# A change to a kernel

A Trainium2 kernel in raw Bass. Each change is traced through the code before it is run; then its result is given, and at the end why.

## The inputs

From the reference program:

~~~python
D_MODEL = 1024
BATCH = 1
SEQ = 512
DEPTH = 2
GRID_W = 64
CTX_LEN = 256
N_MIXERS = 4
HEAD_DIM = 64
ATTN_SCALE = HEAD_DIM ** -0.5
ROPE_THETA = 10000.0
NORM_EPS = 1e-6
Q_BLOCK = 128
N_MOD = 6
DA_HEADS = D_MODEL // (2 * HEAD_DIM)
NA_HEADS = D_MODEL // HEAD_DIM
NA_ROWS_MAX = 8
NA_COLS = 16
LRU_WIDTH = D_MODEL
LRU_BLOCK = 256
LRU_BLOCKS = LRU_WIDTH // LRU_BLOCK
LRU_CONV = 4
LRU_C = 8.0
GQA_Q_HEADS = D_MODEL // HEAD_DIM
GQA_KV_HEADS = GQA_Q_HEADS // 4
D_FF = 4 * D_MODEL
N_META = 16
BLOCK = 128
WINDOW = 128
RET_HEADS = 8
RET_QK_DIM = D_MODEL // 16
RET_V_DIM = D_MODEL // 8
ATT_Q_HEADS = 8
ATT_KV_HEADS = 2
ATT_GROUP = ATT_Q_HEADS // ATT_KV_HEADS
ATT_HEAD_DIM = D_MODEL // 16
ROPE_DIM = ATT_HEAD_DIM // 4
ROPE_THETA_2 = 500000.0
XPOS_THETA = 10000.0
D_FF_2 = 4 * D_MODEL
EPS = 1e-6
NEG_INF = -1e30
RET_QK = RET_HEADS * RET_QK_DIM
RET_V = RET_HEADS * RET_V_DIM
ATT_Q = ATT_Q_HEADS * ATT_HEAD_DIM
ATT_KV = ATT_KV_HEADS * ATT_HEAD_DIM
def setup_inputs(seed=0):
    out = dict(first_inputs(seed))
    for name, value in second_inputs(seed + 1).items():
        if name != "x":
            out[name + "_2"] = value
    return out
def setup_inputs(seed=0):
    import zlib
    import numpy as np
    out = dict(_drawn_inputs(seed))
    spreads = {}
    factors = {'norm1_g': 7.991,
     'a_q_norm_g': 8.0,
     'a_k_norm_g': 8.0,
     'a_lambda_q1': 4.96,
     'a_lambda_k1': 7.683,
     'a_lambda_q2': 4.882,
     'a_lambda_k2': 6.884,
     'a_subln_g': 3.7,
     'b_q_norm_g': 8.0,
     'b_k_norm_g': 8.0,
     'b_rpb': 23.563,
     'norm_mix_post_2': 7.536,
     'norm_ff_pre_2': 2.99,
     'norm_ff_post_2': 9.009,
     'attn_sink_2': 8.0}
    for name, (base, spread) in spreads.items():
        noise = np.random.default_rng([zlib.crc32(name.encode()), seed]).standard_normal(out[name].shape)
        drawn = base * np.exp(spread * noise) if base else spread * noise
        out[name] = jnp.asarray(drawn.astype(out[name].dtype))
    for name, factor in factors.items():
        out[name] = (out[name] * factor).astype(out[name].dtype)
    return out
~~~

## The kernel

This version passes the check below. Parts that the changes do not touch are left out, as marked.

~~~python
import itertools
from contextlib import ExitStack
import numpy as np
import concourse.bass as bass
from concourse import mybir
F32 = mybir.dt.float32
F32R = mybir.dt.float32r
ALU = mybir.AluOpType
ACT = mybir.ActivationFunctionType
AX = mybir.AxisListType.X
P = 128
D = 1024
KT = D // P
N_LAT, N_CTX, N_META = 512, 256, 16
N_ALL = N_LAT + N_CTX
N_HYB = N_META + N_LAT
HD = 64
SCALE = HD ** -0.5
EPS = 1e-6
GRID_W = 64
NEG = -1e30
# ... lines 22 to 26 left out
for _name, _n in (("c", 8), ("c_ctx", 8), ("norm1", 16), ("norm2", 16), ("b_mod", 96),
                  ("a_q", 1), ("a_k", 1), ("subln", 1), ("b_q", 1), ("b_k", 1),
                  ("mix_pre", 16), ("mix_post", 16), ("ff_pre", 16), ("ff_post", 16),
                  ("decay", 32), ("sink", 16)):
# ... lines 31 to 37 stand in the diff
        for s, (lo, hi) in enumerate(spans):
            odd = (hi - lo) % P
            for a, n in ([(lo, odd)] if odd else []) + [(a, P) for a in range(lo + odd, hi, P)]:
                self.tiles.append((s, a, n))
    def rows(self, span):
        return [(i, a, n) for i, (s, a, n) in enumerate(self.tiles) if s == span]
# ... lines 44 to 46 left out
    def then_inc(self, sem, value):
        return self
    def wait_ge(self, sem, value):
        return self
    def matmul(self, *a, **k):
        return self
    transpose = activation = tensor_tensor = tensor_scalar = scalar_tensor_tensor = matmul
    tensor_reduce = tensor_copy = reciprocal = memset = bn_stats = bn_aggr = dma_start = matmul
class Signals:
# ... lines 56 to 59 left out
    def tick(self, sem, *events, by=1):
        if sem not in self.sems:
            self.sems[sem] = self.new("s_" + sem)
        self.count[sem] = self.count.get(sem, 0) + by
        here = (self.sems[sem], self.count[sem])
        self.newest[sem.split("_")[0]] = here
        for event in events:
            self.place[event] = here
        return self.sems[sem], by
    def at(self, *event):
        return self.place.get(event, (None, 0))
# ... lines 71 to 76 left out
    def wait_ge(self, sem, value):
        if value > self.passed.get(id(sem), 0):
            self.passed[id(sem)] = value
            self.engine.wait_ge(sem, value)
# ... lines 81 to 93 left out
        self.reciprocal, self.memset = engine.reciprocal, engine.memset
# ... lines 95 to 106 left out
        self.pieces, self.due, self.share = [iter(p) for p in pieces], 0.0, total / calls
# ... lines 108 to 120 left out
def sweep(n, stages, fill):
    score, expo, turn_weights, values, scale_out, turn_out = stages
# ... lines 123 to 140 left out
def nothing(*i):
# ... lines 142 to 149 left out
def product_cost(tok, kt=KT):
    return sum(sum(cost_T(hi - lo, kt)) for lo, hi in tok.spans)
def program(nc, t):
    stack = ExitStack()
    with stack:
        base = nc.sbuf_base + (-nc.sbuf_base) % 64
        limit = nc.sbuf_top
        def sb(name, shape, dt, offset):
            size = int(np.prod(shape[1:])) * 4
            assert base + offset + size <= limit, (name, base + offset + size - limit)
            return nc.alloc_sbuf_tensor_at(name, shape, dt, offset=base + offset)
# ... lines 161 to 166 left out
        HB = KT * N_ALL * 4
# ... lines 168 to 170 left out
        o_lcl = o_scr + 6 * N_ALL * 4
# ... lines 172 to 175 left out
        X = sb("residual", [P, KT, N_META + N_ALL], F32, o_x)
        SCR = sb("scratch", [P, 6, N_ALL], F32, o_scr)
        con_at = [o_con]
        def con(name, cols):
            ap = sb(name, [P, cols], F32, con_at[0])
            con_at[0] += -(-cols * 4 // 32) * 32
            return ap
# ... lines 183 to 190 stand in the diff
        ROWS = con("mod_rows", 2 * P)[:, :]
        MOD = [con(f"mod{i}", 96) for i in range(2)]
        GS = con("gain_scale", 16)
        LOGD = con("log_decay", 32)
        LAMN = con("neg_lambda", 1)
# ... lines 196 to 200 left out
        HQ = con("query_scale", 2 * 48)
# ... lines 202 to 213 left out
        H_LO = sb("h_lo", [P, KT, N_ALL], F32R, o_h + HB)
        OT = sb("attn_out_T", [P, KT, N_ALL], F32, o_r)
        QK = [sb(f"qk{i}", [P, 4, N_ALL], F32, o_r + HB + i * 4 * N_ALL * 4) for i in range(2)]
        V = [sb(f"v{i}", [P, 6, 256], F32, o_r + HB + 8 * N_ALL * 4 + i * 6 * 256 * 4) for i in range(2)]
        HID = [sb(f"hidden_{n}", [P, KT, N_ALL], F32R, o_r + i * HB) for i, n in enumerate(("hi", "lo"))]
# ... lines 219 to 229 stand in the diff
        TAB = sb("hybrid_tables", [P, 4 * N_HYB + REL_W + 3 * P], F32, o_h + 2 * KT * HYB)
        OR = sb("retention_out_T", [P, KT, N_HYB], F32, o_r)
# ... lines 232 to 247 left out
        TMP = sb("hybrid_tmp", [P, 4, N_HYB], F32, o_lcl)
# ... lines 249 to 265 left out
        signals = Signals(lambda name: stack.enter_context(nc.semaphore(name)))
        tick, at, note = signals.tick, signals.at, signals.note
        OTHERS = ("pe", "act", "dve", "pool")
        ALL, LAT, HALVES = Tokens((0, N_LAT), (N_LAT, N_ALL)), Tokens((0, N_LAT)), Tokens((0, 256), (256, N_LAT))
        HYBRID, LATE = (Tokens((a, N_META + 256), (N_META + 256, N_HYB)) for a in (0, N_META))
        TURN = 3
# ... lines 272 to 278 stand in the diff
        def q_tokens(layer):
# ... lines 280 to 285 stand in the diff
            if qi == 4:
                return 0, N_META, [0], near_meta
# ... lines 288 to 319 left out
        def view_of(*job):
            return BANK[bank_of[job]]
        def tensor_program(e):
# ... lines 323 to 331 left out
            def take(*job):
                b = idle.pop(0)
                if holder[b] is not None:
                    e.wait_ge(*at("free", *holder[b]))
                holder[b] = job
                bank_of[job] = b
                return BANK[b]
            def close(*job):
                idle.append(bank_of[job])
# ... lines 341 to 498 left out
                def rows(k):
                    view = take("mod0", k)
                    e.wait_ge(*at("first", k))
                    e.wait_ge(*at("cs"))
                    for i in range(2):
                        for c in range(KT):
                            m = e.matmul(view[32 * (c % 4):32 * (c % 4) + 32, P * i:P * i + P], csp[:, c, :],
                                         FIRST[2 * k + i][:, c, :], start=(c < 4), stop=(c >= 4))
                    m.then_inc(*tick("pe_mod", ("modp0", k)))
                    return view
# ... lines 509 to 529 left out
            def project_heads(layer, g, w, ready):
# ... lines 531 to 550 left out
                before = None
                for hh in range(2):
                    for kind in range(2):
# ... lines 554 to 559 left out
                        before = (hh, kind)
# ... lines 561 to 583 left out
            def diff_units(g, fill):
                b = g % 2
                def score(i):
                    hh, qt = DIFF[i]
# ... lines 588 to 605 left out
                def expo(i):
                    for part in range(3 if DIFF[i][1] < 4 else 2):
                        close("s", 0, g, i, part)
                def turn_weights(i):
                    e.wait_ge(*at("w", 0, g, i))
                    for part, kts in enumerate((range(first_key(DIFF[i][1]) // P, 4), range(4, 6))):
                        if kts:
# ... lines 613 to 617 left out
                            m.then_inc(*tick("pe_turn", job))
                            close(*job)
                def values(i):
                    hh, qt = DIFF[i]
                    kts = range(first_key(qt) // P, 6)
                    view = take("o", 0, g, i)
                    e.wait_ge(*at("wt", 0, g, i))
                    e.wait_ge(*at("vd", 0, g, 2))
                    for k in kts:
                        m = e.matmul(view[:, 0:P], WT[:, P * k:P * k + P], V[b][:, k, P * hh:P * hh + P],
                                     start=(k == kts[0]), stop=(k == 5))
                    m.then_inc(*tick("pe_value", ("o", 0, g, i)))
                def turn_out(i):
                    close("o", 0, g, i)
                    view = take("ot", 0, g, i)
                    e.wait_ge(*at("out", 0, g, i))
                    e.transpose(view[:, 0:P], ON[i % 2], ident).then_inc(*tick("pe_value", ("ot", 0, g, i)))
                    close("ot", 0, g, i)
                sweep(len(DIFF), (score, expo, turn_weights, values, nothing, turn_out), fill)
                note("pe", "units", 0, g, "pe")
# ... lines 638 to 682 stand in the diff
                tok = q_tokens(layer)
                ready = normed(("n1", layer))
# ... lines 685 to 868 left out
                def turn_out(i):
                    pr, qi, sub = units[i]
                    _, nq, _, _ = geometry(qi)
                    if sub == 1:
                        view = take("ot", 2, layer, i)
                        e.wait_ge(*at("out", 2, layer, i))
                        e.transpose(view[:, 0:nq], AON[0:nq, qi, :], ident[0:nq, 0:nq]).then_inc(
                            *tick("pe_value", ("ot", 2, layer, i)))
                        close("ot", 2, layer, i)
# ... lines 878 to 914 left out
        def scalar_program(e):
# ... lines 916 to 994 left out
            def first_norm():
# ... lines 996 to 998 left out
                for k in range(KT):
                    if k > 2:
                        e.wait_ge(*at("sum", norm, k - 2))
                    to = SCR[:, 3 + k % 2, :] if k else SCR[:, 5, :]
# ... lines 1003 to 1022 left out
            def modulation(layer, m_from, m_to):
                for m0 in range(m_from, m_to, 2):
# ... lines 1025 to 1029 left out
                    e.activation(ROWS, view_of("mod", layer, m0)[:, 0:2 * P], ACT.Copy).then_inc(
                        *tick("act_mod", ("rows", layer, m0)))
                    yield 0.2
            def project_heads(layer, g, w):
# ... lines 1034 to 1036 left out
                before = False
                for hh in range(2):
                    for kind in range(2):
# ... lines 1040 to 1055 left out
                        before = True
                for part in range(3):
                    yield from product_N((w, 16 + 2 * g), 2)
                    job = ("v", layer, g, part)
# ... lines 1060 to 1067 stand in the diff
                for hh in range(2):
                    yield 2.0
            def diff_units(g, fill):
                b = g % 2
                def factor(i, j):
                    hh, qt = DIFF[i]
                    c = 48 * b + 8 * qt + 2 * hh + j
                    return HQ[:, c:c + 1]
                def expo(i):
                    e.wait_ge(*at("max", 0, g, i))
                    e.wait_ge(*(at("w", 0, g, i - 1) if i else at("w", 0, g - 1, 11)))
                    if DIFF[i][1] < 4:
                        for j in range(2):
                            job = ("s", 0, g, i, j)
                            e.activation(SCR[:, j, 0:N_LAT], view_of(*job), ACT.Exp, bias=small(i, 4 + j),
                                         scale=factor(i, j), accum_out=small(i, 6 + j)).then_inc(
                                *tick("act_attn", ("free", *job)))
                        job = ("s", 0, g, i, 2)
                        for j in range(2):
                            m = e.activation(SCR[:, j, N_LAT:N_ALL], view_of(*job)[:, 256 * j:256 * j + 256], ACT.Exp,
                                             bias=small(i, 4 + j), scale=factor(i, j), accum_out=small(i, 8 + j))
                        m.then_inc(*tick("act_attn", ("exp", 0, g, i), ("free", *job)))
                    else:
                        for j in range(2):
                            job = ("s", 0, g, i, j)
                            e.activation(SCR[:, j, N_LAT:N_ALL], view_of(*job)[:, 0:256], ACT.Exp, bias=small(i, 4 + j),
                                         scale=factor(i, j), accum_out=small(i, 6 + j)).then_inc(
                                *tick("act_attn", ("exp", 0, g, i), ("free", *job)))
                def turn_weights(i):
                    e.wait_ge(*(at("o", 0, g, i - 1) if i else at("o", 0, g - 1, 11)))
                    for part, (a, c) in enumerate(ALL.spans):
                        if a >= first_key(DIFF[i][1]):
                            job = ("t", 0, g, i, part)
                            e.wait_ge(*at(*job))
                            e.activation(WT[:, a:c], view_of(*job)[:, 0:c - a], ACT.Copy).then_inc(
                                *tick("act_attn", ("wt", 0, g, i), ("free", *job)))
                def values(i):
                    e.wait_ge(*at("o", 0, g, i))
                    e.wait_ge(*(at("rms", 0, g, i - 1) if i else at("rms", 0, g - 1, 11)))
                    e.activation(JUNK, view_of("o", 0, g, i)[:, 0:P], ACT.Square, accum_out=small(i, 14)).then_inc(
                        *tick("act_attn", ("rms", 0, g, i)))
                def turn_out(i):
                    hh, qt = DIFF[i]
                    k = 2 * g + hh
                    e.wait_ge(*at("ot", 0, g, i))
                    e.wait_ge(*at("subg"))
                    e.activation(OT[:, k, P * qt:P * qt + P], view_of("ot", 0, g, i)[:, 0:P], ACT.Copy,
                                 scale=SUBG[:, 0:1]).then_inc(
                        *tick("act_attn", ("free", "ot", 0, g, i), ("head", 0, k)))
                sweep(len(DIFF), (nothing, expo, turn_weights, values, nothing, turn_out), fill)
# ... lines 1118 to 1142 stand in the diff
                tok = q_tokens(layer)
                run(project_heads(layer, 0, w))
                def head_split(k):
                    e.wait_ge(*at("projected", layer, 3, "pe"))
                    e.wait_ge(*at("head", layer, k))
                    e.activation(H_HI[:, k, 0:tok.n], OT[:, k, 0:tok.n], ACT.Copy).then_inc(
# ... lines 1149 to 1321 left out
                def expo(i):
                    _, nq, ts, _ = geometry(units[i][1])
                    n = 17 + P * len(ts)
                    e.wait_ge(*at("max", 2, layer, i))
                    if i >= 2:
                        e.wait_ge(*at("t", 2, layer, i - 2))
                    e.activation(P_[i % 2][0:nq, 0:n], S_[i % 2][0:nq, 0:n], ACT.Exp, bias=w_small(i, 0, nq),
                                 accum_out=w_small(i, 1, nq)).then_inc(*tick("act_attn", ("w", 2, layer, i)))
# ... lines 1330 to 1339 left out
                def turn_out(i):
                    pr, qi, sub = units[i]
                    q0, nq, _, _ = geometry(qi)
                    if sub == 1:
                        e.wait_ge(*at("ot", 2, layer, i))
                        e.activation(OA[:, pr, q0:q0 + nq], view_of("ot", 2, layer, i)[:, 0:nq], ACT.Copy).then_inc(
                            *tick("act_attn", ("free", "ot", 2, layer, i), ("oa", layer, pr)))
# ... lines 1347 to 1421 left out
        def vector_program(e):
# ... lines 1423 to 1629 left out
            def add_residual(layer, v, k, job, span, a, b, events, *earlier):
                e.wait_ge(*at("modd", layer, 47))
                e.wait_ge(*at(*earlier))
                e.wait_ge(*at("prod", *job, span))
                e.scalar_tensor_tensor(out=x_all(k, b)[:, a:b], in0=view_of(*job, span)[:, 0:b - a],
                                       scalar=mod(layer, v, k, stream(a)), in1=x_all(k, b)[:, a:b], op0=ALU.mult,
                                       op1=ALU.add).then_inc(*tick("dve_norm", *events, ("free", *job, span)))
            def project_heads(layer, g, w):
# ... lines 1638 to 1654 left out
                before = None
                for hh in range(2):
                    for kind in range(2):
# ... lines 1658 to 1661 left out
                        before = (hh, kind)
# ... lines 1663 to 1692 left out
            def diff_units(g, fill):
                b = g % 2
                def score(i):
                    hh, qt = DIFF[i]
# ... lines 1697 to 1712 left out
                    e.scalar_tensor_tensor(out=small(i, 4, 2), in0=small(i, 0, 2), scalar=-1.0, in1=HQ[:, c:c + 2],
                                           op0=ALU.mult, op1=ALU.mult).then_inc(*tick("dve_attn", ("max", 0, g, i)))
                def expo(i):
                    qt = DIFF[i][1]
# ... lines 1717 to 1719 left out
                    if qt < 4:
                        sums = small(i, 10, 2)
                        e.tensor_tensor(sums, small(i, 6, 2), small(i, 8, 2), ALU.add).then_inc(
                            *tick("dve_attn", ("sums", 0, g, i)))
                        e.wait_ge(*at("sums", 0, g, i))
                    e.reciprocal(small(i, 12), sums[:, 1:2]).then_inc(*tick("dve_attn", ("rc", 0, g, i)))
                    e.scalar_tensor_tensor(out=small(i, 13), in0=sums[:, 0:1], scalar=EPS, in1=sums[:, 0:1],
                                           op0=ALU.mult, op1=ALU.mult)
                    e.wait_ge(*at("rc", 0, g, i))
                    e.tensor_scalar(small(i, 15), small(i, 12), sums[:, 0:1], LAMN[:, 0:1], ALU.mult,
                                    ALU.mult).then_inc(*tick("dve_attn", ("ratio", 0, g, i)))
# ... lines 1731 to 1733 left out
                    e.scalar_tensor_tensor(out=SCR[:, 2 + i % 2, k0:N_ALL], in0=SCR[:, 1, k0:N_ALL], scalar=small(i, 15),
                                           in1=SCR[:, 0, k0:N_ALL], op0=ALU.mult, op1=ALU.add).then_inc(
                        *tick("dve_attn", ("w", 0, g, i)))
                def scale_out(i):
                    e.wait_ge(*at("inv", 0, g, i))
                    e.wait_ge(*(at("ot", 0, g, i - 2) if i > 1 else at("ot", 0, g - 1, 10 + i)))
                    e.tensor_scalar(ON[i % 2], view_of("o", 0, g, i)[:, 0:P], small(i, 17), None, ALU.mult).then_inc(
                        *tick("dve_attn", ("out", 0, g, i), ("free", "o", 0, g, i)))
                sweep(len(DIFF), (score, expo, nothing, nothing, scale_out, nothing), fill)
                note("dve", "units", 0, g, "dve")
# ... lines 1744 to 1779 stand in the diff
                tok = q_tokens(layer)
                n = tok.n
# ... lines 1782 to 1786 left out
                def output_part():
                    for k in range(6):
                        head_low(k)
# ... lines 1790 to 1796 stand in the diff
                for g in range(4):
                    if g < 3:
# ... lines 1799 to 1815 left out
            def mlp(name, hid, tok, w1, w2, finish, side=()):
                side = iter(side)
                a, n = tok.spans[0][0], tok.n
                for q in range(4):
                    for m in range(KT):
# ... lines 1821 to 1826 left out
                        e.tensor_tensor(SCR[:, 2 + j, a:n], SCR[:, j, a:n], SCR[:, j, a:n], ALU.mult).then_inc(
# ... lines 1828 to 1989 left out
                def values(i):
                    pr, qi, sub = units[i]
                    _, nq, ts, _ = geometry(qi)
                    e.wait_ge(*at("w", 2, layer, i))
                    e.reciprocal(w_small(i, 2, nq), w_small(i, 1, nq)).then_inc(*tick("dve_attn", ("rc", 2, layer, i)))
                    e.wait_ge(*at("rc", 2, layer, i))
                    e.wait_ge(*at("o", 2, layer, i))
                    if pr:
                        e.wait_ge(*at("ot", 2, layer, len(units) // 4 * (pr - 1) + 2 * qi + 1))
                    e.tensor_scalar(AON[0:nq, qi, HD * sub:HD * sub + HD], view_of("o", 2, layer, i)[0:nq, 0:HD],
                                    w_small(i, 2, nq), None, ALU.mult).then_inc(
                        *tick("dve_attn", ("out", 2, layer, i), ("free", "o", 2, layer, i)))
# ... lines 2002 to 2074 left out
        def pool_program(e):
# ... lines 2076 to 2087 left out
            def inverse_rms(norm, span):
                rows = norm_tokens(norm).rows(span)
# ... lines 2090 to 2101 left out
            def turn(post, norm, count):
                before = post or norm
# ... lines 2104 to 2134 left out
            def project_heads(layer, g):
# ... lines 2136 to 2146 left out
                before = None
                for hh in range(2):
                    for kind in range(2):
# ... lines 2150 to 2154 left out
                        before = (hh, kind)
# ... lines 2156 to 2169 left out
            def diff_units(g, fill):
                def values(i):
                    e.wait_ge(*at("rms", 0, g, i))
                    e.tensor_scalar(small(i, 16), small(i, 14), 1.0 / P, small(i, 13), ALU.mult, ALU.add).then_inc(
                        *tick("pool_attn", ("var", 0, g, i)))
                    e.wait_ge(*at("var", 0, g, i))
                    e.tensor_tensor(small(i, 17), small(i, 16), EXPO[:, 0:1], ALU.pow).then_inc(
                        *tick("pool_attn", ("inv", 0, g, i)))
# ... lines 2178 to 2207 stand in the diff
                def output_part():
                    for k in range(6):
# ... lines 2210 to 2215 left out
                for g in range(4):
# ... lines 2217 to 2219 left out
                    else:
                        run(side)
# ... lines 2222 to 2227 stand in the diff
            def hybrid_layer(layer):
                tok, units = kept(layer), WINDOW[layer]
# ... lines 2230 to 2285 left out
                def score(i):
                    pr, qi, sub = units[i]
# ... lines 2288 to 2397 left out
    return np.ascontiguousarray(np.concatenate(parts, axis=1))
def shape_constants():
# ... lines 2400 to 2406 left out
    axial = swap(i ^ 1)
    xpos = swap(np.where(d < 32, i + 32, i - 32))
    rope = swap(np.where(d < 8, i + 8, np.where(d < 16, i - 8, i)))
# ... lines 2410 to 2416 stand in the diff
    near_meta = np.where(128 + i[None, :] - meta_q <= P, 0.0, NEG).astype(f)
# ... lines 2418 to 2426 stand in the diff
    con_axial = np.concatenate([np.cos(ang), np.sin(ang) * np.where(d % 2 == 0, -1, 1)[:, None]], axis=1).astype(f)
    pos = np.arange(N_HYB, dtype=f)
    fr = (f(10000.0) ** (-np.arange(0, 64, 2, dtype=f) / f(64))).astype(f)
# ... lines 2430 to 2434 left out
    rc = np.where(turned, np.cos(ang), 1.0)
    rs = np.where(turned, np.sin(ang) * np.where(d < 8, -1, 1)[:, None], 0.0)
    rel = np.arange(REL_W)[None, :] - N_LAT - i[:, None]
# ... lines 2438 to 2453 stand in the diff
    for n in "ab":
        wo = a[f"{n}_w_o"][0]
        out[f"{n}_w_o6"] = tiles_of(wo[:6 * P])
        out[f"{n}_w_o2"] = np.ascontiguousarray(
# ... lines 2458 to 2485 left out
~~~

## The check

Each version is built for the chip and then run in the instruction-level simulator with its race detector on. The run must end, and the outputs must be finite and agree with the reference within bounds. A version can fail by a data race, a semaphore race, a deadlock, NaN or inf, wrong values, a read of memory that it has not written, or a refusal by the build. The simulator fills memory that was never written with NaN and refuses most reads of bytes that still belong to an earlier tile. The race detector takes semaphore waits and drains, with what follows from them, as order. Queue order serves between TensorE's matmuls and transposes, except in the row-tile case below; on another engine it does not order a compute instruction's write after an earlier compute instruction's read, whatever the distance. It also counts as data races, when nothing orders them, two engines on one PSUM bank and 32-partition quadrant, reads included; two matmuls from different row tiles of one tiling mode into one bank and quadrant; and two Pool instructions in which different Q7 cores both read or both write the same 16 partitions, the cores being counted from each operand's start partition. A wait on an engine's compute instruction covers its earlier compute instructions. Most reads of SBUF or PSUM bytes last written under another tensor's name are refused, padding included.

## Change 1, to the kernel above

~~~diff
--- before.py
+++ after.py
@@ -31,7 +31,6 @@
     VEC_COLS[_name] = _at
     _at += _n
 N_VEC = _at
-RPB_W = 31 * 13 + GRID_W
 class Tokens:
     def __init__(self, *spans):
         self.spans, self.n, self.tiles = spans, spans[-1][1], []
@@ -183,8 +182,8 @@
         SHARED = con("shape_constants", t["con_shared"].shape[1])
         VEC = con("vectors", N_VEC)
         ident, perm_axial = SHARED[:, 0:128], SHARED[:, 128:256]
-        col_in, col_out = SHARED[:, 256:320], SHARED[:, 320:384]
-        ones, pair_ones, quarters = SHARED[:, 384:385], SHARED[:, 385:387], SHARED[:, 387:389]
+        outside = [SHARED[:, 256 + 32 * i:288 + 32 * i] for i in range(3)]
+        ones, pair_ones, quarters = SHARED[:, 352:353], SHARED[:, 353:355], SHARED[:, 355:357]
         near = con("modulation_or_window_mask", 3 * P)[:, :]
         CS = near[:, 0:8 * 32]
         csp = CS.rearrange("p (k s) -> p k s", s=32)
@@ -219,11 +218,15 @@
         LCL = sb("axial_table", [P, 1024], F32, o_lcl)
         AXC, AXS = LCL[:, 0:512], LCL[:, 512:1024]
         SCR2 = sb("rotate_scratch", [P, 1024], F32, o_lcl + 4096)
-        BAND = [sb(f"band{i}", [P, 14, 64], F32, o_lcl + i * 14 * 64 * 4) for i in range(2)]
-        BIAS = con("bias_rows", RPB_W)
+        BAND = [sb(f"band{i}", [P, 32, 8], F32, o_lcl + i * 256 * 4) for i in range(8)]
+        ROW = con("attn_rows", 3 * P)
         WT = con("weights_T", N_ALL)
-        ON = [BIAS[:, P * i:P * i + P] for i in range(2)]
-        JUNK = BIAS[:, 2 * P:3 * P]
+        ON = [ROW[:, P * i:P * i + P] for i in range(2)]
+        JUNK = ROW[:, 2 * P:3 * P]
+        ATTN = SCR[:, 0:4, :].rearrange("p a b -> p (a b)")
+        NS = [[ATTN[:, 512 * (2 * i + s):512 * (2 * i + s) + 512] for s in range(2)] for i in range(2)]
+        NWT = [ATTN[:, 2048 + 512 * s:2560 + 512 * s] for s in range(2)]
+        V_EDGE = [QK[i][:, 0:2, N_LAT:N_ALL] for i in range(2)]
         SQH = SCR[:, 4:6, :]
         U_HI = sb("u_hi", [P, KT, N_HYB], F32R, o_h)
         U_LO = sb("u_lo", [P, KT, N_HYB], F32R, o_h + KT * HYB)
@@ -272,7 +275,8 @@
         STAT_AT, ROWS_AT = {3: 0, 8: 3}, {3: 1, 8: 6}
         ROW_TILES = [(N_META + P * i, P) for i in range(4)] + [(0, N_META)]
         DIFF = [(hh, qt) for hh in range(2) for qt in range(6)]
-        NEAR = [(tt, qt, sub) for tt in range(2) for sub in range(2) for qt in range(4)]
+        NEAR = [(tt, qt) for tt in range(2) for qt in range(4)]
+        BANDS = [(g, tt, kind, sub) for g in range(4) for tt in range(2) for kind in range(3) for sub in range(2)]
         WINDOW = [[(pr, qi, sub) for pr in range(4) for qi in range(5 - layer) for sub in range(2)]
                   for layer in range(2)]
         MIX_COST = 12 * 0.7 + 6 * 0.2
@@ -280,6 +284,17 @@
             return ALL if layer == 0 else LAT
         def first_key(qt):
             return 0 if qt < 4 else N_LAT
+        def near_kind(qt):
+            return (0, 1, 1, 2)[qt]
+        def near_keys(qt):
+            ctx = (N_LAT, N_ALL)
+            if near_kind(qt) != 1:
+                return [(0, (0, 256)), (256, ctx)] if qt == 0 else [(0, (256, N_ALL))]
+            return [(0, (P * qt + P, P * qt + P + HD)), (HD, (P * qt - HD, P * qt + P)), (256, ctx)]
+        def near_values(b, qt):
+            local = [V[b][:, qt // 2 * 2 + i, :] for i in range(2)] if near_kind(qt) != 1 else \
+                [V_EDGE[b][:, qt - 1, :], V[b][:, qt, :]]
+            return local + [V[b][:, 4, :], V[b][:, 5, :]]
         def small(i, j, n=1):
             return SMALL[:, 32 * (i % 2) + j:32 * (i % 2) + j + n]
         def geometry(qi):
@@ -638,45 +653,41 @@
             def near_units(g, fill):
                 b = g % 2
                 def score(i):
-                    tt, qt, sub = NEAR[i]
-                    r = slice(HD * sub, HD * sub + HD)
+                    tt, qt = NEAR[i]
                     e.wait_ge(*at("kd", 1, g, 1))
-                    for part, (a, c) in enumerate(ALL.spans):
-                        job = ("s", 1, g, i, part)
-                        view = take(*job)
-                        e.matmul(view[:, 0:c - a], QK[b][r, tt, P * qt:P * qt + P], QK[b][r, 2 + tt, a:c],
-                                 start=True, stop=True).then_inc(*tick(("pe_scoreu", "pe_scorel")[sub], job))
-                        close(*job)
+                    views = [take("s", 1, g, i, s) for s in range(2)]
+                    pieces = near_keys(qt)
+                    for to, (a, c) in pieces:
+                        for s in range(2):
+                            r = slice(HD * s, HD * s + HD)
+                            m = e.matmul(views[s][:, to:to + c - a], QK[b][r, tt, P * qt:P * qt + P],
+                                         QK[b][r, 2 + tt, a:c], start=True, stop=True)
+                            if (a, c) == pieces[-1][1]:
+                                m.then_inc(*tick(("pe_scoreu", "pe_scorel")[s], ("s", 1, g, i, s)))
+                    for s in range(2):
+                        close("s", 1, g, i, s)
                 def turn_weights(i):
-                    e.wait_ge(*at("w", 1, g, i))
-                    for part, kts in enumerate((range(4), range(4, 6))):
-                        job = ("t", 1, g, i, part)
-                        view = take(*job)
-                        for k in kts:
-                            m = e.transpose(view[:, P * (k - kts[0]):P * (k - kts[0]) + P],
-                                            SCR[:, 2 + i % 2, P * k:P * k + P], ident)
-                        m.then_inc(*tick("pe_turn", job))
-                        close(*job)
+                    for s in range(2):
+                        view = take("t", 1, g, i, s)
+                        e.wait_ge(*at("n", 1, g, i, s))
+                        for k in range(4):
+                            m = e.transpose(view[:, P * k:P * k + P], NS[i % 2][s][:, P * k:P * k + P], ident)
+                        m.then_inc(*tick("pe_turn", ("t", 1, g, i, s)))
+                        close("t", 1, g, i, s)
                 def values(i):
-                    tt, qt, sub = NEAR[i]
-                    v0 = P * tt + HD * sub
+                    tt, qt = NEAR[i]
                     view = take("o", 1, g, i)
-                    e.wait_ge(*at("wt", 1, g, i))
+                    e.wait_ge(*at("wt", 1, g, i, 0))
+                    e.wait_ge(*at("wt", 1, g, i, 1))
                     e.wait_ge(*at("vd", 1, g, 2))
-                    for k in range(6):
-                        m = e.matmul(view[:, 0:HD], WT[:, P * k:P * k + P], V[b][:, k, v0:v0 + HD],
-                                     start=(k == 0), stop=(k == 5))
+                    for k, v in enumerate(near_values(b, qt)):
+                        for s in range(2):
+                            v0 = P * tt + HD * s
+                            m = e.matmul(view[HD * s:HD * s + HD, 0:P], v[:, v0:v0 + HD], NWT[s][:, P * k:P * k + P],
+                                         start=(k == 0), stop=(k == 3))
                     m.then_inc(*tick("pe_value", ("o", 1, g, i)))
                     close("o", 1, g, i)
-                def turn_out(i):
-                    tt, qt, sub = NEAR[i]
-                    if sub == 1:
-                        view = take("ot", 1, g, i)
-                        e.wait_ge(*at("out", 1, g, i))
-                        e.transpose(view[:, 0:P], OT[:, qt, N_LAT:N_LAT + P], ident).then_inc(
-                            *tick("pe_value", ("ot", 1, g, i)))
-                        close("ot", 1, g, i)
-                sweep(len(NEAR), (score, nothing, turn_weights, values, nothing, turn_out), fill)
+                sweep(len(NEAR), (score, nothing, turn_weights, values, nothing, nothing), fill)
                 note("pe", "units", 1, g, "pe")
             def attention_layer(layer, side):
                 w, wo6, wo2 = (("a_w_qkv", "a_w_o6", "a_w_o2"), ("b_w_qkv", "b_w_o6", "b_w_o2"))[layer]
@@ -1060,8 +1071,11 @@
                     e.wait_ge(*at("prod", *job))
                     for other in OTHERS:
                         e.wait_ge(*at("units", layer, g - 2, other))
-                    e.activation(V[b][:, 2 * part:2 * part + 2, :],
-                                 view_of(*job).rearrange("p (j c) -> p j c", c=2 * P), ACT.Copy).then_inc(
+                    tiles = view_of(*job).rearrange("p (j c) -> p j c", c=2 * P)
+                    if layer == 1 and part < 2:
+                        r = (slice(HD, P), slice(0, HD))[part]
+                        e.activation(V_EDGE[b][r], tiles[r], ACT.Copy)
+                    e.activation(V[b][:, 2 * part:2 * part + 2, :], tiles, ACT.Copy).then_inc(
                         *tick("act_proj", ("vd", layer, g, part), ("free", *job)))
                     if part == 0:
                         yield 1.5
@@ -1118,25 +1132,26 @@
                 note("act", "units", 0, g, "act")
             def near_units(g, fill):
                 def expo(i):
-                    e.wait_ge(*at("max", 1, g, i))
-                    e.wait_ge(*(at("t", 1, g, i - 2, 1) if i > 1 else at("t", 1, g - 1, 14 + i, 1)))
-                    e.activation(SCR[:, 2 + i % 2, :], SCR[:, i % 2, :], ACT.Exp, bias=small(i, 0),
-                                 accum_out=small(i, 1)).then_inc(*tick("act_attn", ("w", 1, g, i)))
+                    for s in range(2):
+                        x = NS[i % 2][s]
+                        e.wait_ge(*at("max", 1, g, i, s))
+                        e.activation(x, x, ACT.Exp, bias=small(i, s), accum_out=small(i, 2 + s)).then_inc(
+                            *tick("act_attn", ("w", 1, g, i, s)))
                 def turn_weights(i):
-                    e.wait_ge(*(at("o", 1, g, i - 1) if i else at("o", 1, g - 1, 15)))
-                    for part, (a, c) in enumerate(ALL.spans):
-                        job = ("t", 1, g, i, part)
+                    e.wait_ge(*(at("o", 1, g, i - 1) if i else at("o", 1, g - 1, 7)))
+                    for s in range(2):
+                        job = ("t", 1, g, i, s)
                         e.wait_ge(*at(*job))
-                        e.activation(WT[:, a:c], view_of(*job)[:, 0:c - a], ACT.Copy).then_inc(
-                            *tick("act_attn", ("wt", 1, g, i), ("free", *job)))
+                        e.activation(NWT[s], view_of(*job), ACT.Copy).then_inc(
+                            *tick("act_attn", ("wt", 1, g, i, s), ("free", *job)))
                 def turn_out(i):
-                    tt, qt, sub = NEAR[i]
-                    if sub == 1:
-                        k = 2 * g + tt
-                        e.wait_ge(*at("ot", 1, g, i))
-                        e.activation(OT[:, k, P * qt:P * qt + P], view_of("ot", 1, g, i)[:, 0:P], ACT.Copy).then_inc(
-                            *tick("act_attn", ("free", "ot", 1, g, i), ("head", 1, k)))
-                sweep(len(NEAR), (nothing, expo, turn_weights, nothing, nothing, turn_out), fill)
+                    tt, qt = NEAR[i]
+                    k = 2 * g + tt
+                    e.wait_ge(*at("o", 1, g, i))
+                    e.activation(OT[:, k, 0:N_LAT].rearrange("p (r c) -> p c r", c=GRID_W)[:, 16 * qt:16 * qt + 16, :],
+                                 view_of("o", 1, g, i)[:, 0:P].rearrange("p (c r) -> p c r", r=8), ACT.Copy).then_inc(
+                        *tick("act_attn", ("free", "o", 1, g, i), ("head", 1, k)))
+                sweep(len(NEAR), (nothing, expo, turn_weights, nothing, turn_out, nothing), fill)
                 note("act", "units", 1, g, "act")
             def attention_layer(layer, side):
                 w, wo6, wo2 = (("a_w_qkv", "a_w_o6", "a_w_o2"), ("b_w_qkv", "b_w_o6", "b_w_o2"))[layer]
@@ -1744,36 +1759,34 @@
             def near_units(g, fill):
                 b = g % 2
                 def score(i):
-                    tt, qt, sub = NEAR[i]
-                    h = 4 * g + 2 * tt + sub
-                    bd = BAND[h % 2][:, 6 - 2 * qt:14 - 2 * qt, :].rearrange("p j c -> p (j c)")
-                    c = 48 * b + 8 * qt + 2 * tt + sub
-                    sc, s_ = HQ[:, c:c + 1], SCR[:, i % 2, :]
+                    tt, qt = NEAR[i]
                     e.wait_ge(*at("hq", 1, g))
-                    e.wait_ge(*at("band", h))
-                    e.wait_ge(*(at("w", 1, g, i - 2) if i > 1 else at("w", 1, g - 1, 14 + i)))
-                    e.wait_ge(*(at("out", 1, g, i - 2) if i > 1 else at("out", 1, g - 1, 14 + i)))
-                    e.wait_ge(*at("s", 1, g, i, 0))
-                    e.scalar_tensor_tensor(out=s_[:, 0:N_LAT], in0=view_of("s", 1, g, i, 0), scalar=sc, in1=bd,
-                                           op0=ALU.mult, op1=ALU.add).then_inc(
-                        *tick("dve_attn", ("free", "s", 1, g, i, 0)))
-                    e.wait_ge(*at("s", 1, g, i, 1))
-                    e.tensor_scalar(s_[:, N_LAT:N_ALL], view_of("s", 1, g, i, 1)[:, 0:256], sc, None,
-                                    ALU.mult).then_inc(*tick("dve_attn", ("sc", 1, g, i), ("free", "s", 1, g, i, 1)))
-                    e.wait_ge(*at("sc", 1, g, i))
-                    e.tensor_reduce(small(i, 0), s_[:, :], AX, ALU.max, negate=True).then_inc(
-                        *tick("dve_attn", ("max", 1, g, i)))
-                def values(i):
-                    tt, qt, sub = NEAR[i]
-                    e.wait_ge(*at("w", 1, g, i))
-                    e.reciprocal(small(i, 2), small(i, 1)).then_inc(*tick("dve_attn", ("rc", 1, g, i)))
+                    for s in range(2):
+                        c = 48 * b + 8 * qt + 2 * tt + s
+                        sc, x, view = HQ[:, c:c + 1], NS[i % 2][s], view_of("s", 1, g, i, s)
+                        n = BANDS.index((g, tt, near_kind(qt), s))
+                        e.wait_ge(*at("band", n))
+                        e.wait_ge(*(at("t", 1, g, i - 2, s) if i > 1 else at("t", 1, g - 1, 6 + i, s)))
+                        e.wait_ge(*at("s", 1, g, i, s))
+                        e.scalar_tensor_tensor(out=x[:, 0:256], in0=view[:, 0:256], scalar=sc,
+                                               in1=BAND[n % 8][:, :, :].rearrange("p j r -> p (j r)"), op0=ALU.mult,
+                                               op1=ALU.add)
+                        e.tensor_scalar(x[:, 256:512], view[:, 256:512], sc, None, ALU.mult).then_inc(
+                            *tick("dve_attn", ("sc", 1, g, i, s), ("free", "s", 1, g, i, s)))
+                    for s in range(2):
+                        e.wait_ge(*at("sc", 1, g, i, s))
+                        e.tensor_reduce(small(i, s), NS[i % 2][s], AX, ALU.max, negate=True).then_inc(
+                            *tick("dve_attn", ("max", 1, g, i, s)))
+                def expo(i):
+                    for s in range(2):
+                        e.wait_ge(*at("w", 1, g, i, s))
+                    e.reciprocal(small(i, 4, 2), small(i, 2, 2)).then_inc(*tick("dve_attn", ("rc", 1, g, i)))
                     e.wait_ge(*at("rc", 1, g, i))
-                    e.wait_ge(*at("o", 1, g, i))
-                    e.wait_ge(*(at("ot", 1, g, 4 + qt) if tt else at("ot", 1, g - 1, 12 + qt)))
-                    e.tensor_scalar(OT[:, qt, N_LAT + HD * sub:N_LAT + HD * sub + HD], view_of("o", 1, g, i)[:, 0:HD],
-                                    small(i, 2), None, ALU.mult).then_inc(
-                        *tick("dve_attn", ("out", 1, g, i), ("free", "o", 1, g, i)))
-                sweep(len(NEAR), (score, nothing, nothing, values, nothing, nothing), fill)
+                    for s in range(2):
+                        x = NS[i % 2][s]
+                        e.tensor_scalar(x, x, small(i, 4 + s), None, ALU.mult).then_inc(
+                            *tick("dve_attn", ("n", 1, g, i, s)))
+                sweep(len(NEAR), (score, expo, nothing, nothing, nothing, nothing), fill)
                 note("dve", "units", 1, g, "dve")
             def attention_layer(layer, side):
                 w, wo6, wo2 = (("a_w_qkv", "a_w_o6", "a_w_o2"), ("b_w_qkv", "b_w_o6", "b_w_o2"))[layer]
@@ -1790,7 +1803,8 @@
                         yield 0.3
                     for m in range(KT):
                         def evacuate(span, lo, hi):
-                            add_residual(layer, 2, m, ("wo6", layer, m), span, lo, hi, [("xo6", layer, m)], "none")
+                            add_residual(layer, 2, m, ("wo6", layer, m), span, lo, hi, [("xo6", layer, m)],
+                                         *(("grid", m) if layer else ("none",)))
                         yield from product_T((wo6, m), tok, evacuate, 6)
                 side = iter(side)
                 units, calls = ((diff_units, 3 * len(DIFF)), (near_units, 3 * len(NEAR)))[layer]
@@ -2178,30 +2192,40 @@
                 sweep(len(DIFF), (nothing, nothing, nothing, values, nothing, nothing), fill)
                 note("pool", "units", 0, g, "pool")
             def near_units(g, fill):
-                made = set()
-                def band(h):
-                    made.add(h)
-                    bd = BAND[h % 2]
-                    e.wait_ge(*at("b1", h - 1))
-                    e.dma_start(BIAS[:, :], t["rpb"][h]).then_inc(*tick("dma_rpb", ("rpb", h), by=16))
-                    shifted = bass.AP(BIAS, 0, [[RPB_W, P], [31, 14], [1, GRID_W]])
-                    ci = col_in.unsqueeze(1).to_broadcast([P, 14, 64])
-                    co = col_out.unsqueeze(1).to_broadcast([P, 14, 64])
-                    e.wait_ge(*at("rpb", h))
-                    e.wait_ge(*(at("sc", 1, g, 4 * (h % 4 - 2) + 3) if h % 4 > 1 else
-                                at("sc", 1, g - 1, 4 * (h % 4 + 2) + 3)))
-                    e.tensor_tensor(bd[:, :, :], shifted, ci, ALU.mult).then_inc(*tick("pool_attn", ("b1", h)))
-                    e.wait_ge(*at("b1", h))
-                    e.tensor_tensor(bd[:, :, :], bd[:, :, :], co, ALU.add).then_inc(*tick("pool_attn", ("band", h)))
+                def bands(n):
+                    for s in range(2):
+                        before = BANDS[n + s - 8] if n + s >= 8 else None
+                        if before:
+                            e.wait_ge(*at("sc", 1, before[0], 4 * before[1] + (0, 2, 3)[before[2]], before[3]))
+                        h, kind = 4 * g + 2 * BANDS[n][1] + s, BANDS[n][2]
+                        if BANDS[n][0] > g:
+                            h += 4
+                        e.dma_start(BAND[(n + s) % 8][:, :, :].rearrange("p j r -> p (j r)"),
+                                    t["rpb"][3 * h + kind]).then_inc(*tick(f"dma_rpb{s}", ("rpb", n + s), by=16))
+                    for s in range(2):
+                        x = BAND[(n + s) % 8][:, :, :]
+                        e.wait_ge(*at("rpb", n + s))
+                        e.tensor_tensor(x, x, outside[kind].unsqueeze(2).to_broadcast([P, 32, 8]), ALU.add).then_inc(
+                            *tick("pool_attn", ("band", n + s)))
                 def score(i):
-                    tt, qt, sub = NEAR[i]
-                    h = 4 * g + 2 * tt + sub
-                    if qt == 0 and h not in made:
-                        band(h)
-                    if qt == 1 and h + 1 < 4 * g + 4:
-                        band(h + 1)
+                    tt, qt = NEAR[i]
+                    n = BANDS.index((g, tt, near_kind(qt), 0))
+                    if (g, i) == (0, 0):
+                        bands(n)
+                    if qt != 2 and n + 2 < len(BANDS):
+                        bands(n + 2)
                 sweep(len(NEAR), (score, nothing, nothing, nothing, nothing, nothing), fill)
                 note("pool", "units", 1, g, "pool")
+            def to_rows():
+                for k in range(KT):
+                    x, tmp = X[:, k, N_META:N_META + N_LAT], WT[:, 0:N_LAT]
+                    for span in range(2):
+                        e.wait_ge(*at("nt", ("n1", 1), k, span))
+                    e.wait_ge(*at("grid", k - 1))
+                    e.tensor_copy(tmp.rearrange("p (r c) -> p c r", c=GRID_W),
+                                  x.rearrange("p (c r) -> p c r", r=8)).then_inc(*tick("pool_norm", ("gridx", k)))
+                    e.wait_ge(*at("gridx", k))
+                    e.tensor_copy(x, tmp).then_inc(*tick("pool_norm", ("grid", k)))
             def attention_layer(layer, side):
                 tok = q_tokens(layer)
                 run(project_heads(layer, 0))
@@ -2222,6 +2246,8 @@
                         fill = Fill(calls, 1.8 + KT * product_cost(tok, 6), output_part())
                     units(g, fill)
                     fill.rest()
+                    if (layer, g) == (1, 0):
+                        to_rows()
                 fence("wo", layer)
                 turn(None, ("n2", layer), KT)
                 fence("mlp", layer)
@@ -2410,7 +2436,8 @@
     col = np.arange(GRID_W)
     start = np.clip(col - 8, 0, GRID_W - 16)
     inside = (col[None, :] >= start[:, None]) & (col[None, :] < start[:, None] + 16)
-    inside = np.tile(inside, (2, 1)).astype(f)
+    outside = np.where(inside[near_columns()[0][:, i // 8][:, :, None], near_columns()[1][:, None, :]], 0.0, NEG)
+    outside = outside.transpose(1, 0, 2).reshape(P, 3 * 32)
     j = np.arange(3 * P)[None, :]
     near = np.where(np.abs(j - P - i[:, None]) <= P, 0.0, NEG).astype(f)
     meta_q = 112 + np.arange(P)[:, None]
@@ -2418,9 +2445,9 @@
     ones = np.ones((P, 1), f)
     pair_ones = (i[:, None] // HD == np.arange(2)[None, :]).astype(f)
     quarters = (i[:, None] % 32 == np.arange(2)[None, :]).astype(f)
-    shared = np.concatenate([np.eye(P, dtype=f), axial, inside, (1 - inside) * f(NEG),
+    shared = np.concatenate([np.eye(P, dtype=f), axial, outside,
                              ones, pair_ones, quarters], axis=1).astype(f)
-    tok = np.arange(N_LAT)
+    tok = by_columns(np.arange(N_LAT))
     inv = (f(10000.0) ** (-np.arange(16, dtype=f) / f(16))).astype(f)
     ang = np.concatenate([(tok // GRID_W).astype(f)[:, None] * inv, (tok % GRID_W).astype(f)[:, None] * inv], axis=1)
     ang = ang[:, d // 2].T.astype(f)
@@ -2438,16 +2465,22 @@
     con_hybrid = np.concatenate([xc, xs, rc, rs, rel, xpos, rope, near_meta], axis=1).astype(f)
     return {"con_shared": shared, "con_near": near, "con_axial": np.ascontiguousarray(con_axial),
             "con_hybrid": np.ascontiguousarray(con_hybrid)}
+def by_columns(x):
+    return np.ascontiguousarray(x.reshape(8, GRID_W, -1).swapaxes(0, 1).reshape(x.shape))
+def near_columns():
+    q = np.stack([np.arange(16) + 16 * i for i in (0, 1, 3)])
+    return q, np.stack([np.arange(32), np.r_[32:40, 8:32], 32 + np.arange(32)])
 def layout(a):
     out = shape_constants()
     out["vec"] = host_vectors(a)
     lam = np.stack([a[n].reshape(-1) for n in ("a_lambda_q1", "a_lambda_k1", "a_lambda_q2", "a_lambda_k2")])
     out["lambdas"] = np.ascontiguousarray(np.broadcast_to(lam.reshape(1, -1), (P, 4 * HD)))
     rows = lambda x: np.ascontiguousarray(x.reshape(-1, KT, P).transpose(2, 1, 0))
-    out["x"], out["ctx"], out["meta"] = rows(a["x"][0]), rows(a["ctx"][0]), rows(a["meta_tokens_2"])
-    flat = np.concatenate([np.zeros(P, np.float32), a["b_rpb"].reshape(-1), np.zeros(P, np.float32)])
-    start = P + 15 * 31 * np.arange(16)[:, None] + (31 + 15 - 31 * (np.arange(P) // 64) - np.arange(P) % 64)[None, :]
-    out["rpb"] = np.stack([np.stack([flat[i:i + RPB_W] for i in row]) for row in start])
+    out["x"], out["ctx"], out["meta"] = rows(by_columns(a["x"][0])), rows(a["ctx"][0]), rows(a["meta_tokens_2"])
+    qc, kc = near_columns()
+    c, r = np.clip(kc[:, None, :] - qc[:, :, None], -15, 15) + 15, np.arange(8)[None, :] - np.arange(8)[:, None] + 7
+    out["rpb"] = np.ascontiguousarray(
+        a["b_rpb"][0][:, r[None, None, :, None, :], c[:, :, None, :, None]].reshape(48, P, 256))
     for n in "ab":
         w = a[f"{n}_w_qkv"][0]
         out[f"{n}_w_qkv"] = np.concatenate([tiles_of(w[:, :2 * D]), wide_tiles(w[:, 2 * D:])])
~~~

### Trace

1. Hunks in order.
- `RPB_W` goes.
- `SHARED` holds three 32-column `outside` masks, with `ones` at 352.
- `BAND` becomes eight [P,32,8] tiles. `BIAS` becomes `ROW`, 384 columns. `ATTN`, `NS` and `NWT` view `SCR` slots 0..3, and `V_EDGE` views `QK[i][:,0:2,512:768]`.
- `NEAR` has 8 units and `BANDS` 48 entries. `near_kind`, `near_keys` and `near_values` are new.
- TensorE near units: two score banks, two transpose banks, one value bank.
- ScalarE: extra `V_EDGE` copy, in-place exp, `NWT` copies, reordered `OT` write.
- VectorE: `wo6` waits on `grid`; the near units normalise before the transpose.
- Pool: `bands` (DMA plus mask add) and `to_rows`.
- Host: column order for x and the axial table, new `rpb`.

2. Host masks. Old width is 256+128+5=389; new is 256+96+5=357, matching slices 256..352, 352, 353:355, 355:357. `near_columns()[0][:, i // 8]` is (3,128), so the mask is (3,128,32) and after the transpose (128,96). `inside` stays boolean now that `.astype(f)` is gone, so it selects correctly in `np.where`.

3. Token order. `by_columns` puts row r, column c at 8c+r. Tile qt holds columns 16qt..16qt+15. The window start is clip(col-8,0,48).
- qt=0 needs columns 0..22; keys 0..255 are columns 0..31.
- qt=1 needs 8..38; pieces 256..319 (columns 32..39) and 64..255 (columns 8..31) match `np.r_[32:40, 8:32]`.
- qt=2 gets 384..447 and 192..383, the same shifted by 16 columns, and no clipping occurs there.
- qt=3 gets 256..767, whose local part is columns 32..63.
Each bank has 512 fp32 columns, full. All eight rows lie in the row window.

4. Bias gather. r is (1,1,8,1,8) and c is (3,16,1,32,1), giving (16,3,16,8,32,8), reshaped to (48,128,256). The partition is 8*column+row and the free index is key column by row. Index `3 * h + kind` fits. The signs match the old code: key row minus query row plus 7, key column minus query column plus 15. The leading dimension behind `a["b_rpb"][0]` is not printed; the other b weights also take `[0]`.

5. `V_EDGE`. Part 0 copies partitions 64..127 of tiles 0 and 1; part 1 copies 0..63 of tiles 2 and 3. Edge 0 is therefore tokens 256..319 then 64..127, and edge 1 is 384..447 then 192..255. These are the first 128 keys of qt=1 and qt=2. The next value tile is `V[b][:, qt, :]`: 128..255 and 256..383. Correct.
Could the edge be overwritten by q? Layer 1 uses `LAT` for q, so columns 512.. of slots 0 and 1 should be idle; the q code is left out. Readers of g-2 are covered by the `units` waits just above. The untagged edge copy precedes the ticked `vd` on ScalarE, and TensorE waits `vd` part 2, which covers it.

6. TensorE scores. s=0 uses partitions 0..63 and s=1 64..127, hence different row tiles, but `views[s]` are different banks. All pieces for one s stay in one row tile, and its last increment covers them. Pieces fill disjoint columns with `start=True`; a later start clears bits, not data.

7. TensorE values. Output is `view[64s:64s+64, 0:128]`, K=128, M=64. The two groups open together in one bank. The Trainium skill's PSUM page makes the zero region bank × written quadrants: here 0..63 and 64..127, disjoint, so neither start clears the other. Both are in one row tile. The last matmul carries `o`.

8. Bank turnover. `s` is freed by `sc`, `t` by each `NWT` copy, `o` by the `OT` copy. Every taken job has a `free` event. Two score banks are held at once, fewer than the three of the diff units.

9. VectorE unit i. It waits `t(i-2,s)` (at g change `6 + i`, right for 8 units) before writing `NS[i%2][s]`. That transpose followed `n(i-2,s)`, which followed `w`, so TensorE reads, ScalarE bias reads and VectorE's own reads of `small(.,4+s)` are ordered. The reduce waits `sc`, which covers the preceding `scalar_tensor_tensor`. Reciprocal waits both `w`; the scaling waits `rc`.
Is `small(i,2+s)` overwritten by ScalarE while the reciprocal of i-2 reads it? ScalarE waits `max(i,s)`, later on VectorE than `rc(i-2)`. The old code had score(i) wait VectorE's own `out(i-2)` from a later stage, so the sweep order admits this.

10. `SCR` span. `NS` ends at 2047 and `NWT` covers 2048..3071, exactly four 768-column slots, all used by the old near units. `NWT` is rewritten after `o(i-1)` or `o(g-1,7)`. The row `NS` → transpose → `NWT` has no cross overlap.

11. Bands. `BAND` spans 8192 bytes from `o_lcl`, exactly `LCL` plus `SCR2`; the old pair already overlapped both, up to 7168. Does layer 1 still use the last 1024 bytes of `SCR2`? Its name is rotate scratch and layer 1 drops the table; the uses are left out.
Trips: i=0 makes 0,1 and 2,3; i=1 makes 4,5; i=2 none; i=3 makes 6,7; i=4 makes 8,9 after `sc` of i=0. Band 10 waits `sc` of i=2, the last kind-1 reader. i=7 makes 12,13 with h raised by 4. The last, 46 and 47, comes at g=3, i=5; at i=7 n+2=48 stops. No wait targets a future unit. Each DMA semaphore has one transfer in flight, since `bands` waits both before returning.

12. `OT`. The destination (r c)→c r and source (c r)→c r give row order. `head` is the last of four ticks on one semaphore. The removed `OT` scratch and `ot` jobs leave no wait behind. A first write over old hidden data follows `o`, later on TensorE than the MLP.

13. `to_rows`. tmp[64r+c]=x[8c+r]. The read-back waits `gridx`; the next k waits `grid` k-1 before reusing `WT`, which layer 1 otherwise no longer uses. `grid -1` gives value 0, no wait. Are n1's reads of X finished? It waits `nt` for both spans of each k; the tick is left out, but the name belongs to that norm's tiles. VectorE's `wo6` residual waits `grid m`, in g=3, long after g=0. H was made before and stays in column order, as its q, k and v need. The later output adds come after `wo6` on VectorE.

14. Weighing. No fault was found. Riskiest are `to_rows` rewriting X, closed by the `nt` and `grid` waits, and the edge copy inside `QK`, closed by the `units` and `vd` waits. Left-out lines (meaning of `nt`, q width, `SCR2`) keep some doubt, mostly for a race. The forecast is a pass.

Verdict before the run: it passes the check (chance of passing: 80 in 100).

### Result

The version passed the check. It also gave the right result on a Trainium2 chip.

## Why change 1 passed

A near version failed with a data race:

~~~text
RaceCondition: Single-core race (core 0)
WRITE(weights_T_100) without proper synchronization with prior op READ(weights_T_100) which is Pool instruction #210, but this WRITE is only synchronized with Pool instructions through #209.
Prior Instruction I-40767 :  PL TensorCopy wait:S[s_pool_norm]>=36 out=[dt.float32@residual_58_set+16:[[6272, 128], [1, 512]]] in=[dt.float32@weights_T_100_set:[[768, 128], [1, 512]]]  update:S[s_pool_norm]++1
Current Instruction I-40768 :  PL TensorCopy out=[dt.float32@weights_T_100_set:[[768, 128], [1, 64], [64, 8]]] in=[dt.float32@residual_58_set+800:[[6272, 128], [1, 512]]]  update:S[s_pool_norm]++1
~~~

From that version to this one:

~~~diff
--- before.py
+++ after.py
@@ -1152,5 +1152,5 @@
                                  view_of("o", 1, g, i)[:, 0:P].rearrange("p (c r) -> p c r", r=8), ACT.Copy).then_inc(
                         *tick("act_attn", ("free", "o", 1, g, i), ("head", 1, k)))
-                sweep(len(NEAR), (nothing, expo, turn_weights, nothing, nothing, turn_out), fill)
+                sweep(len(NEAR), (nothing, expo, turn_weights, nothing, turn_out, nothing), fill)
                 note("act", "units", 1, g, "act")
             def attention_layer(layer, side):
@@ -2222,4 +2222,5 @@
                     for span in range(2):
                         e.wait_ge(*at("nt", ("n1", 1), k, span))
+                    e.wait_ge(*at("grid", k - 1))
                     e.tensor_copy(tmp.rearrange("p (r c) -> p c r", c=GRID_W),
                                   x.rearrange("p (c r) -> p c r", r=8)).then_inc(*tick("pool_norm", ("gridx", k)))
~~~

The easiest place to break was `to_rows`. Every `k` bounces its residual row through the same `WT[:, 0:N_LAT]`: the first `tensor_copy` writes it, and the second, after `gridx`, reads it back. The next first copy overwrites bytes that the previous second copy read, both on Pool. `e.wait_ge(*at("grid", k - 1))` orders that pair; for `k` = 0 there is nothing earlier and no wait.

The near version lacks that line, and its message fits exactly. Prior I-40767 reads `weights_T_100` and writes `residual_58` at +16, so `k` = 0. Current I-40768 writes `weights_T_100` from +800 = 784 + 16, so `k` = 1. The wait for 36 had covered Pool only through #209, the first copy, while the read is #210. The `nt` waits did not cover it.

The deciding rule comes from the check as described and the message: off TensorE, queue order does not place a compute instruction's write after an earlier compute instruction's read. The `turn_out` stage move has no part in this message. All operands cover 128 partitions from the same start, so each core meets only its own rows; harm on a chip without the wait is not run.

Elsewhere, the value groups stay safe by writing disjoint quadrants, and score halves use separate banks.

The trace in hindsight. Step 13 decided it: "the next k waits `grid` k-1 before reusing `WT`" names the very line whose absence failed in the near version. Recounted: bands span 8 × 256 × 4 = 8192 bytes; bands 46 and 47 are made at g=3, i=5, where n = 44; `NWT` ends at 3071 of 4 × 768 = 3072.

Steps that rested on left-out lines: 5 (q width), 11 (`SCR2` in layer 1), 13 (`nt` ticks, `WT` otherwise unused in layer 1) and 4 (leading dimension of `b_rpb`). The simulator pass settles these for the check, and the chip run gave the right result. Step 14 ranked `to_rows` among the two riskiest but credited the `nt` and `grid` waits for X, rather than `grid` for `WT`; step 13 had the latter.

To carry over. When a loop on Pool reuses one scratch buffer, check that each trip's first write waits on the previous trip's last read, even when both are Pool instructions; a wait on the producing copy covers only the instructions up to it.
